# Softmax mixture rebuilt around max-shifted exponentials, diagonal-matrix matmuls accumulating in PSUM, and dependencies tracked by the framework

A Trainium2 kernel in Tile, reviewed for correctness before it was run.

## The reference

~~~python
import numpy as np
def setup_inputs():
    batch, seq, vocab = 32, 128, 4096
    num_heads = 4
    return {
        "logits": np.random.randn(batch, seq, num_heads, vocab).astype(np.float32),
        "prior": np.random.randn(batch, seq, num_heads).astype(np.float32),
    }
def reference(logits: np.ndarray, prior: np.ndarray) -> np.ndarray:
    prior_probs = np.exp(prior - prior.max(axis=-1, keepdims=True))
    prior_probs = prior_probs / prior_probs.sum(axis=-1, keepdims=True)
    softmax = np.exp(logits - logits.max(axis=-1, keepdims=True))
    softmax = softmax / softmax.sum(axis=-1, keepdims=True)
    mixture = np.sum(prior_probs[..., None] * softmax, axis=2)
    return mixture.astype(np.float32)
import numpy as _np_drawn
_drawn = setup_inputs
def setup_inputs():
    _np_drawn.random.seed(118628612)
    return _drawn()
~~~

## The kernel before

This version passed the check below.

~~~python
from contextlib import ExitStack
import concourse.bass as bass
import concourse.tile as tile
from concourse import bass_utils, mybir
from concourse._compat import with_exitstack
FP32 = mybir.dt.float32
AF = mybir.ActivationFunctionType
ALU = mybir.AluOpType
AX = mybir.AxisListType
def early_transfers(nc):
    blocks = nc.main_func.blocks
    def of(block, engine, opcode):
        return next(
            (i for i in block.instructions if i.engine == engine and i.opcode == opcode), None
        )
    for engine in (mybir.EngineType.SP, mybir.EngineType.Activation):
        body = next(b for b in blocks[1:] if of(b, engine, "DMACopy"))
        ins = of(body, engine, "DMACopy")
        assert not ins.sync_info.on_wait
        body.instructions.remove(ins)
        drain = of(blocks[0], engine, "Drain")
        blocks[0].instructions.insert(blocks[0].instructions.index(drain), ins)
def ahead(nc, pairs):
    for first, then in pairs:
        block = next(b for b in nc.main_func.blocks if first in list(b.instructions))
        block.instructions.remove(first)
        block.instructions.insert(block.instructions.index(then), first)
@with_exitstack
def kernel_body(
    ctx: ExitStack,
    tc: tile.TileContext,
    logits: bass.AP,
    prior: bass.AP,
    out: bass.AP,
):
    nc = tc.nc
    nc.at_finalize(early_transfers)
    pairs = []
    nc.at_finalize(lambda nc: ahead(nc, pairs))
    B, S, H, V = logits.shape
    assert prior.shape == (B, S, H)
    assert out.shape == (B, S, V)
    P = 128
    J = 2
    R = P * J
    G = B * S // R
    U = G * J
    assert G * R == B * S and G <= 32 and H == 4
    lg = logits.rearrange("b s h v -> (b s) h v").rearrange("(g p j) h v -> g j p h v", p=P, j=J)
    ov = out.rearrange("b s v -> (b s) v").rearrange("(g p j) v -> g j p v", p=P, j=J)
    pv = prior.rearrange("b s h -> (b s) h").rearrange("(k r) h -> k r h", r=P)
    cpool = ctx.enter_context(tc.tile_pool(name="cpool", bufs=1))
    psum = ctx.enter_context(tc.tile_pool(name="psum", bufs=1, space=bass.MemoryType.PSUM))
    before = {}
    def only(ins, *keep):
        for k in keep:
            tc.add_manual_dep(
                ins.ins,
                k.ins.name,
                mybir.DependencyInfo(mybir.DependencyClass.Sync, mybir.DependencyReason.DATA),
                reason="all that this instruction waits for",
            )
        tc.declare_no_dep(
            ins.ins,
            group="loop",
            keep=[k.ins for k in keep] + before.get(ins.ins.engine, []),
            reason="covered by the waits that are kept",
        )
        tc.add_to_no_dep_group("loop", ins.ins)
        before[ins.ins.engine] = [ins.ins]
        return ins
    ltile = cpool.tile([P, 2, H, V], FP32, name="ltile")
    loads = {}
    exps = {}
    adds = {}
    stores = {}
    def load(u):
        if u == 0 or u >= U - 3:
            cuts = (0, 2, 3, 4) if u == U - 1 else (0, 2, 4)
        else:
            cuts = (0, H)
        for h, to in zip(cuts, cuts[1:]):
            ld = nc.scalar.dma_start(
                out=ltile[:, u % 2, h:to], in_=lg[u // J, u % J, :, h:to, :]
            )
            if u >= 2:
                only(ld, adds[u - 2, 0] if h == 0 else exps[u - 2, to - 1])
            else:
                only(ld)
            for k in range(h, to):
                loads[u, k] = ld
    def store(u, acc, eng, lo=0, hi=V):
        st = eng.dma_start(out=ov[u // J, u % J, :, lo:hi], in_=acc[:, lo:hi])
        stores[u] = only(st, adds[u, H - 1])
    assert 2 * G == 32
    pr = cpool.tile([2 * G, P, H], FP32, name="pr")
    pn = cpool.tile([2 * G, H, P], FP32, name="pn")
    pmax = cpool.tile([2 * G, P], FP32, name="pmax")
    pp = cpool.tile([P, J, H, 2 * G + 1], FP32, name="pp")
    dsum = cpool.tile([P, U, H], FP32, name="dsum")
    rden = cpool.tile([P, U, H], FP32, name="rden")
    coeff = cpool.tile([P, U, H], FP32, name="coeff")
    ebuf1 = cpool.tile([P, V], FP32, name="ebuf1")
    ebuf2 = psum.tile([P, V], FP32, name="ebuf2")
    ebuf3 = cpool.tile([P, V], FP32, name="ebuf3")
    obuf = cpool.tile([P, 2, V], FP32, name="obuf")
    with tc.manual_schedule():
        load(0)
        nc.sync.dma_start(out=pr, in_=pv)
        load(1)
        nc.vector.reduce_max(pmax, pr, axis=AX.X)
        nc.vector.tensor_sub(pr, pr, pmax.unsqueeze(2).to_broadcast([2 * G, P, H]))
        nc.scalar.activation(pr, pr, AF.Exp)
        nc.vector.reduce_sum(pmax, pr, axis=AX.X)
        nc.vector.reciprocal(pmax, pmax)
        nc.vector.tensor_mul(
            pn.rearrange("k h r -> k r h"), pr, pmax.unsqueeze(2).to_broadcast([2 * G, P, H])
        )
        pq = pn.rearrange("k h (p j) -> k j h p", j=J)
        for t in range(P // 32):
            c = 1 - t // 2
            nc.vector.transpose(
                pp[32 * t : 32 * (t + 1), :, :, c : c + 2 * G],
                pq[:, :, :, 32 * (t % 2) : 32 * (t % 2 + 1)],
            )
        late = False
        for u in range(U):
            bufd = u < U - 2
            lt = ltile[:, u % 2]
            acc = obuf[:, u % 2] if bufd else lt[:, 0]
            es = (lt[:, 0], ebuf1, ebuf2, ebuf3) if bufd else [lt[:, h] for h in range(H)]
            ppu = pp[:, u % J, :, 2 * (u // J) + 1]
            def exp(h, *keep):
                ex = nc.scalar.activation(
                    es[h], lt[:, h], AF.Exp, accum_out=dsum[:, u, h : h + 1]
                )
                keep = (loads[u, h],) + keep
                if bufd and u and h in (1, 2):
                    keep += (adds[u - 1, 1 if h == 1 else H - 1],)
                exps[u, h] = only(ex, *keep)
            def weigh(h, n, *keep):
                rc = nc.vector.reciprocal(rden[:, u, h : h + n], dsum[:, u, h : h + n])
                only(rc, exps[u, h + n - 1])
                mul = nc.gpsimd.tensor_mul(
                    coeff[:, u, h : h + n], rden[:, u, h : h + n], ppu[:, h : h + n]
                )
                return only(mul, rc, *keep)
            def add(h, mul, lo=0, hi=V):
                if h == 0:
                    st = nc.vector.tensor_scalar(
                        out=acc[:, lo:hi], in0=es[h][:, lo:hi], scalar1=coeff[:, u, h : h + 1],
                        scalar2=None, op0=ALU.mult,
                    )
                    adds[u, h] = only(st, mul)
                else:
                    st = nc.vector.scalar_tensor_tensor(
                        out=acc[:, lo:hi], in0=es[h][:, lo:hi], scalar=coeff[:, u, h : h + 1],
                        in1=acc[:, lo:hi], op0=ALU.mult, op1=ALU.add,
                    )
                    adds[u, h] = only(st, mul, adds[u, h - 1])
            free = (stores[u - 2],) if bufd and u >= 2 else ()
            if u < U - 4:
                sets = ((0, H),)
            elif u == U - 2:
                sets = ((0, 2), (2, 3), (3, 4))
            else:
                sets = ((0, 2), (2, 4))
            for h in range(H):
                if h == 2 and 0 < u < U - 3:
                    store(u - 1, obuf[:, (u - 1) % 2], nc.sync)
                if h == 2 and u == U - 1:
                    store(u - 1, ltile[:, (u - 1) % 2, 0], nc.scalar)
                if h == 1 and late:
                    load(u + 1)
                    pairs.append((loads[u + 1, 0].ins, exps[u, 0].ins))
                    late = False
                exp(h, *(free if sets[0][1] == H and h == H - 1 else ()))
                g = next((g for g, to in sets if to == h + 1), None)
                if g is None:
                    continue
                mul = weigh(g, h + 1 - g, *(free if g == 0 and h < H - 1 else ()))
                for k in range(g, h + 1):
                    n = 2 if u == U - 1 and k == H - 1 else 1
                    w = V // n
                    for c in range(n):
                        add(k, mul, c * w, (c + 1) * w)
                        if n > 1:
                            store(u, acc, nc.scalar, c * w, (c + 1) * w)
            late = u + 2 < U - 3
            if u + 2 < U and not late:
                load(u + 2)
            if u == U - 2:
                for k in (u - 2, u - 1):
                    store(k, obuf[:, k % 2], nc.scalar)
_INS = ['logits', 'prior']
_OUTS = [((32, 128, 4096), 'float32')]
def kernel(**inputs):
    import numpy as _np
    import concourse.bacc as _bacc
    import concourse.tile as _tile
    from concourse import mybir as _mybir
    from concourse.bass_utils import run_bass_kernel_spmd as _run
    nc = _bacc.Bacc("TRN2", target_bir_lowering=False, num_devices=1)
    arrays, args = {}, []
    for name in _INS:
        a = _np.ascontiguousarray(inputs[name])
        if a.dtype.kind in "iu":
            a = a.astype(_np.int64)
        arrays[f"in_{name}_dram"] = a
        args.append(nc.dram_tensor(f"in_{name}_dram", a.shape, _mybir.dt.from_np(a.dtype), kind="ExternalInput").ap())
    for i, (shape, dtype) in enumerate(_OUTS):
        dt = _mybir.dt.from_np(_np.dtype(dtype))
        args.append(nc.dram_tensor(f"out_{i}_dram", shape, dt, kind="ExternalOutput").ap())
    with _tile.TileContext(nc) as tc:
        kernel_body(tc, *args)
    r = _run(nc, [arrays], core_ids=[0])
    got = tuple(r.results[0][f"out_{i}_dram"] for i in range(len(_OUTS)))
    return got[0]
~~~

## The change

The rewrite subtracts each row's maximum before the exponential. It moves most of the weighted sum over heads to the tensor engine: heads 0 to 2 are multiplied by a diagonal matrix holding prior probability over denominator and accumulated in PSUM, one bank per 512 columns. Head 3 is added during evacuation, with the vector engine taking six banks and the scalar and GpSimd engines the last two. The hand-kept dependency lists and the instruction moves at finalization give way to automatic tracking over four two-head load slots and two paired output buffers.

~~~diff
--- before.py
+++ after.py
@@ -6,26 +6,11 @@
 FP32 = mybir.dt.float32
 AF = mybir.ActivationFunctionType
 ALU = mybir.AluOpType
 AX = mybir.AxisListType
-def early_transfers(nc):
-    blocks = nc.main_func.blocks
-    def of(block, engine, opcode):
-        return next(
-            (i for i in block.instructions if i.engine == engine and i.opcode == opcode), None
-        )
-    for engine in (mybir.EngineType.SP, mybir.EngineType.Activation):
-        body = next(b for b in blocks[1:] if of(b, engine, "DMACopy"))
-        ins = of(body, engine, "DMACopy")
-        assert not ins.sync_info.on_wait
-        body.instructions.remove(ins)
-        drain = of(blocks[0], engine, "Drain")
-        blocks[0].instructions.insert(blocks[0].instructions.index(drain), ins)
-def ahead(nc, pairs):
-    for first, then in pairs:
-        block = next(b for b in nc.main_func.blocks if first in list(b.instructions))
-        block.instructions.remove(first)
-        block.instructions.insert(block.instructions.index(then), first)
+P = 128
+J = 2
+BANK = 512
 @with_exitstack
 def kernel_body(
     ctx: ExitStack,
     tc: tile.TileContext,
@@ -33,82 +18,86 @@
     prior: bass.AP,
     out: bass.AP,
 ):
     nc = tc.nc
-    nc.at_finalize(early_transfers)
-    pairs = []
-    nc.at_finalize(lambda nc: ahead(nc, pairs))
     B, S, H, V = logits.shape
-    assert prior.shape == (B, S, H)
-    assert out.shape == (B, S, V)
-    P = 128
-    J = 2
     R = P * J
     G = B * S // R
     U = G * J
-    assert G * R == B * S and G <= 32 and H == 4
+    assert G * R == B * S and 2 * G == 32 and H == 4 and V == 8 * BANK
     lg = logits.rearrange("b s h v -> (b s) h v").rearrange("(g p j) h v -> g j p h v", p=P, j=J)
-    ov = out.rearrange("b s v -> (b s) v").rearrange("(g p j) v -> g j p v", p=P, j=J)
+    ov = out.rearrange("b s v -> (b s) v").rearrange("(g p j) v -> g p j v", p=P, j=J)
     pv = prior.rearrange("b s h -> (b s) h").rearrange("(k r) h -> k r h", r=P)
     cpool = ctx.enter_context(tc.tile_pool(name="cpool", bufs=1))
     psum = ctx.enter_context(tc.tile_pool(name="psum", bufs=1, space=bass.MemoryType.PSUM))
-    before = {}
-    def only(ins, *keep):
-        for k in keep:
-            tc.add_manual_dep(
-                ins.ins,
-                k.ins.name,
-                mybir.DependencyInfo(mybir.DependencyClass.Sync, mybir.DependencyReason.DATA),
-                reason="all that this instruction waits for",
-            )
-        tc.declare_no_dep(
-            ins.ins,
-            group="loop",
-            keep=[k.ins for k in keep] + before.get(ins.ins.engine, []),
-            reason="covered by the waits that are kept",
-        )
-        tc.add_to_no_dep_group("loop", ins.ins)
-        before[ins.ins.engine] = [ins.ins]
-        return ins
-    ltile = cpool.tile([P, 2, H, V], FP32, name="ltile")
-    loads = {}
-    exps = {}
-    adds = {}
-    stores = {}
-    def load(u):
-        if u == 0 or u >= U - 3:
-            cuts = (0, 2, 3, 4) if u == U - 1 else (0, 2, 4)
-        else:
-            cuts = (0, H)
-        for h, to in zip(cuts, cuts[1:]):
-            ld = nc.scalar.dma_start(
-                out=ltile[:, u % 2, h:to], in_=lg[u // J, u % J, :, h:to, :]
-            )
-            if u >= 2:
-                only(ld, adds[u - 2, 0] if h == 0 else exps[u - 2, to - 1])
-            else:
-                only(ld)
-            for k in range(h, to):
-                loads[u, k] = ld
-    def store(u, acc, eng, lo=0, hi=V):
-        st = eng.dma_start(out=ov[u // J, u % J, :, lo:hi], in_=acc[:, lo:hi])
-        stores[u] = only(st, adds[u, H - 1])
-    assert 2 * G == 32
+    slots = [cpool.tile([P, 2, V], FP32, name=f"slot{i}") for i in range(4)]
+    obufs = [cpool.tile([P, J, V], FP32, name=f"obuf{i}") for i in range(2)]
+    acc = psum.tile([P, V], FP32, name="acc")
+    ident = cpool.tile([P, P], FP32, name="ident")
+    diag = [cpool.tile([P, P], FP32, name=f"diag{h}") for h in range(3)]
     pr = cpool.tile([2 * G, P, H], FP32, name="pr")
     pn = cpool.tile([2 * G, H, P], FP32, name="pn")
     pmax = cpool.tile([2 * G, P], FP32, name="pmax")
     pp = cpool.tile([P, J, H, 2 * G + 1], FP32, name="pp")
-    dsum = cpool.tile([P, U, H], FP32, name="dsum")
-    rden = cpool.tile([P, U, H], FP32, name="rden")
-    coeff = cpool.tile([P, U, H], FP32, name="coeff")
-    ebuf1 = cpool.tile([P, V], FP32, name="ebuf1")
-    ebuf2 = psum.tile([P, V], FP32, name="ebuf2")
-    ebuf3 = cpool.tile([P, V], FP32, name="ebuf3")
-    obuf = cpool.tile([P, 2, V], FP32, name="obuf")
+    nmax = [cpool.tile([P, U], FP32, name=f"nmax{h}") for h in range(H)]
+    dsum = [cpool.tile([P, U], FP32, name=f"dsum{h}") for h in range(H)]
+    rden = [cpool.tile([P, U], FP32, name=f"rden{h}") for h in range(H)]
+    last = cpool.tile([P, U], FP32, name="last")
+    DVE_COLS = 6 * BANK
+    def slot(u, h):
+        return slots[(2 * u + h // 2) % 4][:, h % 2]
+    def load(u, half, cuts=(0, 2)):
+        for a, b in zip(cuts, cuts[1:]):
+            nc.scalar.dma_start(
+                out=slots[(2 * u + half) % 4][:, a:b],
+                in_=lg[u // J, u % J, :, 2 * half + a : 2 * half + b, :],
+            )
+    def obuf(u):
+        return obufs[(u // J) % 2][:, u % J]
+    def prob(u, h):
+        return pp[:, u % J, h, 2 * (u // J) + 1 : 2 * (u // J) + 2]
+    def top(u, h):
+        nc.vector.tensor_reduce(
+            out=nmax[h][:, u : u + 1], in_=slot(u, h), axis=AX.X, op=ALU.max, negate=True
+        )
+        nc.scalar.activation(
+            slot(u, h), slot(u, h), AF.Exp, bias=nmax[h][:, u : u + 1],
+            accum_out=dsum[h][:, u : u + 1],
+        )
+    def recip(u, h):
+        nc.vector.reciprocal(rden[h][:, u : u + 1], dsum[h][:, u : u + 1])
+    def matmuls(u, h):
+        nc.gpsimd.tensor_scalar(
+            out=diag[h], in0=ident, scalar1=rden[h][:, u : u + 1], scalar2=prob(u, h),
+            op0=ALU.mult, op1=ALU.mult,
+        )
+        for b in range(V // BANK):
+            cols = slice(b * BANK, (b + 1) * BANK)
+            nc.tensor.matmul(
+                acc[:, cols], lhsT=diag[h], rhs=slot(u, h)[:, cols],
+                start=h == 0, stop=h == H - 2,
+            )
+    def weight(u):
+        recip(u, H - 1)
+        nc.gpsimd.tensor_mul(
+            last[:, u : u + 1], rden[H - 1][:, u : u + 1], prob(u, H - 1)
+        )
+    def merge(u, lo, hi):
+        nc.vector.scalar_tensor_tensor(
+            out=obuf(u)[:, lo:hi], in0=slot(u, H - 1)[:, lo:hi], scalar=last[:, u : u + 1],
+            in1=acc[:, lo:hi], op0=ALU.mult, op1=ALU.add,
+        )
     with tc.manual_schedule():
-        load(0)
+        load(0, 0)
         nc.sync.dma_start(out=pr, in_=pv)
-        load(1)
+        load(0, 1)
+        load(1, 0)
+        load(1, 1)
+        nc.gpsimd.memset(ident, 1.0)
+        nc.gpsimd.affine_select(
+            out=ident, in_=ident, compare_op=ALU.is_equal, fill=0.0, base=0,
+            pattern=[[-1, P]], channel_multiplier=1,
+        )
         nc.vector.reduce_max(pmax, pr, axis=AX.X)
         nc.vector.tensor_sub(pr, pr, pmax.unsqueeze(2).to_broadcast([2 * G, P, H]))
         nc.scalar.activation(pr, pr, AF.Exp)
         nc.vector.reduce_sum(pmax, pr, axis=AX.X)
@@ -122,77 +111,52 @@
             nc.vector.transpose(
                 pp[32 * t : 32 * (t + 1), :, :, c : c + 2 * G],
                 pq[:, :, :, 32 * (t % 2) : 32 * (t % 2 + 1)],
             )
-        late = False
         for u in range(U):
-            bufd = u < U - 2
-            lt = ltile[:, u % 2]
-            acc = obuf[:, u % 2] if bufd else lt[:, 0]
-            es = (lt[:, 0], ebuf1, ebuf2, ebuf3) if bufd else [lt[:, h] for h in range(H)]
-            ppu = pp[:, u % J, :, 2 * (u // J) + 1]
-            def exp(h, *keep):
-                ex = nc.scalar.activation(
-                    es[h], lt[:, h], AF.Exp, accum_out=dsum[:, u, h : h + 1]
+            w = u - 1
+            top(u, 0)
+            if w >= 0:
+                weight(w)
+                nc.gpsimd.tensor_scalar(
+                    out=slot(w, 3)[:, DVE_COLS:], in0=slot(w, 3)[:, DVE_COLS:],
+                    scalar1=rden[3][:, w : w + 1], scalar2=prob(w, 3),
+                    op0=ALU.mult, op1=ALU.mult,
                 )
-                keep = (loads[u, h],) + keep
-                if bufd and u and h in (1, 2):
-                    keep += (adds[u - 1, 1 if h == 1 else H - 1],)
-                exps[u, h] = only(ex, *keep)
-            def weigh(h, n, *keep):
-                rc = nc.vector.reciprocal(rden[:, u, h : h + n], dsum[:, u, h : h + n])
-                only(rc, exps[u, h + n - 1])
-                mul = nc.gpsimd.tensor_mul(
-                    coeff[:, u, h : h + n], rden[:, u, h : h + n], ppu[:, h : h + n]
+                merge(w, 0, 2 * BANK)
+                nc.scalar.copy(obuf(w)[:, DVE_COLS:], acc[:, DVE_COLS:])
+            top(u, 1)
+            recip(u, 0)
+            if w >= 0:
+                merge(w, 2 * BANK, 4 * BANK)
+                merge(w, 4 * BANK, 6 * BANK)
+            matmuls(u, 0)
+            if w >= 0:
+                nc.gpsimd.tensor_add(
+                    obuf(w)[:, DVE_COLS:], obuf(w)[:, DVE_COLS:], slot(w, 3)[:, DVE_COLS:]
                 )
-                return only(mul, rc, *keep)
-            def add(h, mul, lo=0, hi=V):
-                if h == 0:
-                    st = nc.vector.tensor_scalar(
-                        out=acc[:, lo:hi], in0=es[h][:, lo:hi], scalar1=coeff[:, u, h : h + 1],
-                        scalar2=None, op0=ALU.mult,
-                    )
-                    adds[u, h] = only(st, mul)
-                else:
-                    st = nc.vector.scalar_tensor_tensor(
-                        out=acc[:, lo:hi], in0=es[h][:, lo:hi], scalar=coeff[:, u, h : h + 1],
-                        in1=acc[:, lo:hi], op0=ALU.mult, op1=ALU.add,
-                    )
-                    adds[u, h] = only(st, mul, adds[u, h - 1])
-            free = (stores[u - 2],) if bufd and u >= 2 else ()
-            if u < U - 4:
-                sets = ((0, H),)
-            elif u == U - 2:
-                sets = ((0, 2), (2, 3), (3, 4))
-            else:
-                sets = ((0, 2), (2, 4))
-            for h in range(H):
-                if h == 2 and 0 < u < U - 3:
-                    store(u - 1, obuf[:, (u - 1) % 2], nc.sync)
-                if h == 2 and u == U - 1:
-                    store(u - 1, ltile[:, (u - 1) % 2, 0], nc.scalar)
-                if h == 1 and late:
-                    load(u + 1)
-                    pairs.append((loads[u + 1, 0].ins, exps[u, 0].ins))
-                    late = False
-                exp(h, *(free if sets[0][1] == H and h == H - 1 else ()))
-                g = next((g for g, to in sets if to == h + 1), None)
-                if g is None:
-                    continue
-                mul = weigh(g, h + 1 - g, *(free if g == 0 and h < H - 1 else ()))
-                for k in range(g, h + 1):
-                    n = 2 if u == U - 1 and k == H - 1 else 1
-                    w = V // n
-                    for c in range(n):
-                        add(k, mul, c * w, (c + 1) * w)
-                        if n > 1:
-                            store(u, acc, nc.scalar, c * w, (c + 1) * w)
-            late = u + 2 < U - 3
-            if u + 2 < U and not late:
-                load(u + 2)
-            if u == U - 2:
-                for k in (u - 2, u - 1):
-                    store(k, obuf[:, k % 2], nc.scalar)
+                if u + 1 < U:
+                    load(u + 1, 1, (0, 2) if u + 1 < U - 1 else (0, 1, 2))
+                if w % J == J - 1:
+                    eng = nc.sync if w < U - J - 1 else nc.scalar
+                    eng.dma_start(out=ov[w // J], in_=obufs[(w // J) % 2])
+                elif w == U - 2:
+                    nc.sync.dma_start(out=ov[w // J, :, w % J], in_=obuf(w))
+            top(u, 2)
+            recip(u, 1)
+            matmuls(u, 1)
+            top(u, 3)
+            recip(u, 2)
+            matmuls(u, 2)
+            if u + 2 < U:
+                load(u + 2, 0)
+        u = U - 1
+        weight(u)
+        for lo in (0, V // 2):
+            merge(u, lo, lo + V // 2)
+            nc.sync.dma_start(
+                out=ov[u // J, :, u % J, lo : lo + V // 2], in_=obuf(u)[:, lo : lo + V // 2]
+            )
 _INS = ['logits', 'prior']
 _OUTS = [((32, 128, 4096), 'float32')]
 def kernel(**inputs):
     import numpy as _np
~~~

## The check

The check is the build for the chip, then a run in the instruction-level simulator with its race detector on. The run must end, and the outputs must be finite and agree with the reference within bounds. The ways it can end:

A. it passes
B. a data race: two accesses to the same memory (SBUF, PSUM or DRAM) that nothing orders, a PSUM bank conflict among them
C. a semaphore race: a wait that different increments can meet, or an increment or clear that is not ordered with a wait and can change what the wait sees
D. deadlock or hang: instructions wait on each other for ever, whether the build finds the cycle, the simulator stops, or the run times out
E. NaN or inf turns up in an output or on the way
F. wrong values: finite, but they differ from the reference by more than the check allows
G. a read of memory that was never written or still holds another tile's data, or an access out of bounds
H. the build refuses the kernel: no space, an operand or instruction that the hardware rules do not allow, or a check of the builder such as low-precision accumulation
I. the chip stops the program with an error

## The review, before the run

**Ordering in general.** `only`, `declare_no_dep`, `early_transfers` and `ahead` are gone. Every access now goes through the framework's own RAW, WAR and WAW tracking, in the code order that `manual_schedule` keeps. Each wait therefore points to an earlier instruction in the trace, which closes off cycles among the five queues.

**Load slots.**
- `slot(u, h)` is `slots[(2*u + h//2) % 4]`. The prologue fills slots 0 to 3 with (0,0), (0,1), (1,0) and (1,1).
- `load(u + 2, 0)` ends trip u and overwrites the slot of (u,0). Its last readers, `matmuls(u, 0)` and `matmuls(u, 1)`, come earlier in the trace.
- `load(u + 1, 1)` targets 2u+3, which is 2u−1 mod 4, the slot of (w,1). `matmuls(w, 2)`, the three merges, the in-place GpSimd scale and `tensor_add` all precede it.
- Coverage: half 0 is loaded for u=2..31 at trips 0..29, and half 1 for u=2..31 at trips 1..30. Nothing is missed or loaded twice.

**PSUM.**
- `acc` is 16 KiB, exactly eight banks, and each matmul writes one full bank. `start=h == 0` clears only its own bank. Heads 1 and 2 add to it, and `stop` falls on h=2, before any read.
- Merges read banks 0–1, 2–3 and 4–5, and `scalar.copy` reads 6–7, so the DVE and ACT ranges share no bank.
- All four reads precede `matmuls(u, 0)` in the trace, so the next start waits bank by bank. GpSimd touches only SBUF.

**Diagonals.** `diag[h]` is one buffer per head. Its rewrite on trip u waits for the PE reads of trip u−1. All 128×128 elements are written. Off-diagonal zeros meet finite exponentials, so no NaN arises.

**Tail columns 3072..4095.** GpSimd scales `slot(w, 3)[:, DVE_COLS:]` in place after `weight(w)` wrote `rden[3]`. ACT copies `acc` into `obuf`, then `tensor_add` sums the two. The merges stop at 6*BANK, so no column is weighted twice. The last trip merges both 2048-column halves on DVE, without the GpSimd scale.

**ACT queue blocking.** `load(u + 1, 1)` makes ACT wait for GpSimd's `tensor_add`, which sits behind `diag[0]` in the Pool queue. That needs `recip(u, 0)` and `exp(u, 0)`; both precede the load in the trace, and so does the ACT copy. There is no cycle.

**Outputs.** Pairs are stored for w=1,3,…,29 (w=29 on the scalar queue). Row block 30 goes alone through `elif w == U - 2`, and block 31 in two halves. `obufs` alternates by w//2, so the write at w=4 waits on the store issued for w=1. The view `g p j v` matches the buffer's [P, J, V].

**Prior.** The transposes are unchanged. The column read, 2*(u//J)+1, runs 1 to 31 and is written on all partitions for both values of `c`.

**Space.** Slots take 131072 bytes, outputs 65536, and the rest 9376, for 205984 bytes per partition. The Trainium skill's page "SBUF — State Buffer" gives about 208 KiB (212992 bytes) usable.

**Operand rules.** Each merge has one PSUM tensor input, within the limit on the skill's "PSUM — Partial Sum Buffer" page. Matmul N is 512 fp32. DVE instructions with two tensor inputs start both at partition 0.

**Numerics.** All arithmetic is fp32. If `negate=True` had a different convention, the shift would still cancel in the softmax, and for N(0,1) inputs nothing overflows. `accum_out` without initialization is carried over from the passing version.

**Least trust.** The newly used operand forms: `affine_select` with `is_equal`, and GpSimd `tensor_scalar` with two [P,1] pointers. Both pointers are fp32, so they have the same dtype, as one instruction requires. Keeping 1.0 where p−i equals 0 and filling 0 elsewhere gives the identity. A builder refusal here is the main remaining risk. The next is several waits meeting on one matmul or DMA, which the framework must split up.

A 86%, B 3%, C 1%, D 2%, E 1%, F 2%, G 1%, H 4%, I 0%

Forecast: A.

## The result

The version passed the check. It also gave the right result on a Trainium2 chip.

## Why

No run with a part left out is shown, so the reasons below come from the code. That the whole passes, and gives the right result on the chip, is what the runs show. The altered versions described below were not run.

**Load slots.** The four tiles hold half-loads under the index `(2 * u + half) % 4`. `load(u + 2, 0)` ends trip u and overwrites the tile of heads 0 and 1 of u; `matmuls(u, 0)` and `matmuls(u, 1)` stand before it. `load(u + 1, 1)` overwrites the tile of heads 2 and 3 of w = u − 1, because 2u + 3 equals 2u − 1 modulo 4. It stands after the merges, the in-place GpSimd scale and the `tensor_add` of w. Tracking makes a load wait for readers traced before it, not for readers traced after it. Had `load(u + 1, 1)` been written ahead of `merge(w, 0, 2 * BANK)`, head 3 of w would have been replaced by head 3 of u + 1 before it was added.

**One accumulator for all trips.** `acc` fills all eight banks, so it has no second copy. `matmuls(w, 2)` closes the sums near the end of trip w. In trip u three merges read banks 0–1, 2–3 and 4–5, and `nc.scalar.copy` reads banks 6–7. All four are traced before `matmuls(u, 0)`. Placing `matmuls(u, 0)` above the second and third merges would have let head 0 of u overwrite sums not yet read.

**Start flags.** Each matmul covers one whole bank, and `start=h == 0` is set once per bank per trip. Clearing a bank's written-bits therefore cannot touch another open group. With two groups open at once in one bank and the same quadrants, the second start would have made the first group's next matmul overwrite instead of add.

**Head 3 in two forms.** For row blocks 0 to 30, columns 0 to 3071 take their weight inside `merge`, from `last`. Columns 3072 to 4095 are scaled in place by GpSimd and then added. Row block 31, finished after the loop, gets no in-place scale, and its two merges cover all 4096 columns. Scaling there too would have applied the weight twice to the tail.

**Queues.** A chain across engines to check is on the scalar queue, where `load(u + 1, 1)` waits for `tensor_add`. On GpSimd that add comes after the `diag[0]` write of trip u. The write needs `recip(u, 0)`, which needs the exponential of `top(u, 0)`. That exponential, and the scalar copy that `tensor_add` reads, both stand before the load on the scalar queue. In each of these waits the holder precedes the waiter, so this chain forms no cycle.

**Output buffers.** `obufs[(u // J) % 2]` returns to the same buffer every four values of `u`. The store of the pair ending at w = 1 is issued in trip 2, and the buffer is next written for w = 4 in trip 5. Row block 30 is stored alone and block 31 in two halves, so each output element is stored once.

**Space and numerics.** The SBUF tiles add up to 205984 bytes per partition. That leaves about 6,800 bytes of the about 212,800 usable, so a fifth slot of 32768 bytes would not have fitted. The maximum shift multiplies numerator and denominator by the same factor, and the identity's off-diagonal zeros meet finite exponentials.

**Not settled.** The pass does not show how many waits tracking placed, nor which of them decide the result. It does not show how large the error was within the bounds. That `manual_schedule` keeps code order is read from its name and use. The pass is consistent with that reading, but nothing shown prints the emitted order.

## On a chip

The chip run shown gave the right result, so for this kernel the question of correct values is answered for that run. A simulator pass alone leaves timing open: the Trainium skill's page "PSUM — Partial Sum Buffer" says that two engines in one bank and quadrant at once raise a collision error on hardware, and how far the engines' reads and writes overlap in time there is not shown by anything printed. Speed on the chip rests on nothing shown.

## The review in hindsight

The forecast was right. The step that decided it was the check that every last reader stands before its overwriter: "All four reads precede `matmuls(u, 0)` in the trace", together with the modulo count for `load(u + 1, 1)`. With the hand-kept dependency lists gone, that order is what automatic tracking needs.

The space sum of 205984 bytes and the check that no tail column is weighted twice also closed real doubts with numbers.

There are two gaps. The review did not discuss `top`, where the exponential overwrites `slot(u, h)` in place after the vector engine has read it for the maximum; the reduce is traced first, so tracking can make the exponential wait for it. It also took the code-order behaviour of `manual_schedule` as given. The least-trusted places, `affine_select` and the GpSimd `tensor_scalar` with two pointers, were accepted by the build.

## What to carry to other kernels

When hand-declared dependencies are replaced by automatic tracking, check for each reused buffer that every last reader is written in the code before the instruction that overwrites it, and work out the modulo index with numbers. When a PSUM accumulator fills all banks and has no second copy, list its readers by bank and place them against the next matmul with `start`; on trn2 a start clears the written-bits of its whole bank in the quadrants it writes. Where the last trip takes a different path, count that every column is weighted once and every output block is stored once.
